# A change to a kernel

A Trainium2 kernel in raw Bass. Each change is traced through the code before it is run; then its result is given, and at the end why.

## The inputs

From the reference program:

~~~python
D_MODEL = 1024
BATCH = 1
SEQ = 512
DEPTH = 1
RET_HEADS = 4
RET_DK = 64
RET_DV = 128
RET_CHUNK = 128
DSA_HEADS = 8
DSA_KV_HEADS = 2
DSA_HD = 64
IDX_HEADS = 8
IDX_HD = 64
TOPK_MAX = 256
Q_BLOCK = 128
N_EXPERTS = 32
TOP_K = 4
D_EXPERT = D_MODEL
SWIGLU_LIMIT = 7.0
SWIGLU_ALPHA = 1.702
MOE_BLOCK = 128
EPS = 1e-6
RET_W = RET_HEADS * RET_DV
DSA_W = DSA_HEADS * DSA_HD
MIX_W = RET_W + DSA_W
IN_SPLITS = (RET_HEADS * RET_DK,
             RET_HEADS * RET_DK,
             RET_W,
             RET_W,
             DSA_HEADS * DSA_HD,
             DSA_KV_HEADS * DSA_HD,
             DSA_KV_HEADS * DSA_HD,
             IDX_HEADS * IDX_HD,
             IDX_HD,
             IDX_HEADS)
IN_COLS = sum(IN_SPLITS)
kernel_name = 'hybrid_retention_dsa_moe_layer'
_drawn_inputs = setup_inputs
def setup_inputs(seed: int = 0) -> dict:
    key = jax.random.key(seed)
    ks = jax.random.split(key, 16)
    f32 = jnp.float32
    def nrm(k, shape, scale):
        return jax.random.normal(k, shape, f32) * scale
    return {
        'x': nrm(ks[0], (BATCH, SEQ, D_MODEL), 1.0),
        'c': nrm(ks[1], (BATCH, D_MODEL), 1.0),
        'ada_w': nrm(ks[2], (DEPTH, D_MODEL, 6 * D_MODEL), 0.5 * D_MODEL ** -0.5),
        'ada_b': nrm(ks[3], (DEPTH, 6 * D_MODEL), 0.02),
        'norm1_g': 1.0 + nrm(ks[4], (DEPTH, D_MODEL), 0.02),
        'w_in': nrm(ks[5], (DEPTH, D_MODEL, IN_COLS), D_MODEL ** -0.5),
        'mix_scale': 1.0 + nrm(ks[6], (DEPTH, MIX_W), 0.02),
        'w_o': nrm(ks[7], (DEPTH, MIX_W, D_MODEL), MIX_W ** -0.5),
        'norm2_g': 1.0 + nrm(ks[8], (DEPTH, D_MODEL), 0.02),
        'router_w': nrm(ks[9], (DEPTH, D_MODEL, N_EXPERTS), D_MODEL ** -0.5),
        'router_b': nrm(ks[10], (DEPTH, N_EXPERTS), 0.01),
        'w_gu': nrm(ks[11], (DEPTH, N_EXPERTS, D_MODEL, 2 * D_EXPERT), D_MODEL ** -0.5),
        'b_gu': nrm(ks[12], (DEPTH, N_EXPERTS, 2 * D_EXPERT), 0.01),
        'w_down': nrm(ks[13], (DEPTH, N_EXPERTS, D_EXPERT, D_MODEL), D_EXPERT ** -0.5),
        'b_down': nrm(ks[14], (DEPTH, N_EXPERTS, D_MODEL), 0.01),
        'final_g': 1.0 + nrm(ks[15], (D_MODEL,), 0.02),
    }
def setup_inputs(seed=0):
    import zlib
    import numpy as np
    out = dict(_drawn_inputs(seed))
    spreads = {}
    factors = {'norm1_g': 3.105,
     'mix_scale': 6.937,
     'norm2_g': 11.527,
     'router_b': 21.462,
     'b_gu': 43.538,
     'b_down': 180.167,
     'final_g': 22.802}
    for name, (base, spread) in spreads.items():
        noise = np.random.default_rng([zlib.crc32(name.encode()), seed]).standard_normal(out[name].shape)
        drawn = base * np.exp(spread * noise) if base else spread * noise
        out[name] = __import__('jax').numpy.asarray(drawn.astype(out[name].dtype))
    for name, factor in factors.items():
        out[name] = (out[name] * factor).astype(out[name].dtype)
    return out
~~~

## The kernel

This version passes the check below. Parts that the changes do not touch are left out, as marked.

~~~python
import math
from contextlib import ExitStack
import numpy as np
import concourse.bass as bass
from concourse import mybir
ALU = mybir.AluOpType
ACT = mybir.ActivationFunctionType
AX = mybir.AxisListType
F32 = mybir.dt.float32
F32R = mybir.dt.float32r
BF16 = mybir.dt.bfloat16
I32 = mybir.dt.int32
U32 = mybir.dt.uint32
P = 128
D = 1024
S = 512
T = S // P
KD = D // P
EPS = 1e-6
RH, RDV = 4, 128
AH, AG, HD = 8, 2, 64
IH = 8
N_SEL = min(256, S // 4)
E = 32
# ... lines 25 to 30 left out
OVER = (S * K) // (CAP + 1)
ITEMS = E + OVER
# ... lines 33 to 42 left out
GU, DN = 8, 4
CHUNKS = GU + DN
PARTS = 4
# ... lines 46 to 77 left out
def build(nc, x, c, ada_w, ada_b, norm1_g, w_in, mix_scale, w_o, norm2_g, router_w, router_b,
# ... lines 79 to 83 left out
    xn2_dram = nc.dram_tensor("xn2_rows", (S, D), F32, kind="Internal").ap()
    g_dram = nc.dram_tensor("g_rows", (2, D), F32, kind="Internal").ap()
    sum_dram = nc.dram_tensor("sum_rows", (S, D), F32, kind="Internal").ap()
# ... lines 87 to 90 left out
    with ctx:
        def sb(name, shape, dt=F32):
            return ctx.enter_context(nc.sbuf_tensor(name, shape, dt))
        def sem(name):
            return ctx.enter_context(nc.semaphore(name))
        banks = ctx.enter_context(nc.psum_tensor("bank", [P, 4096], F32))
        bank = [banks[:, 512 * i:512 * i + 512] for i in range(8)]
        ring = sb("ring", [P, SLOTS * SLOT])
        xs = sb("xs", [P, T, D])
# ... lines 100 to 102 left out
        def view(at, *dims):
            n = int(np.prod(dims))
            assert at + n <= AREA, (at, dims)
            v = area[:, at:at + n]
            if len(dims) == 2:
                v = v.rearrange("p (a b) -> p a b", a=dims[0])
            if len(dims) == 3:
                v = v.rearrange("p (a b c) -> p a b c", a=dims[0], b=dims[1])
            return v
# ... lines 112 to 123 left out
        xn = view(3072, T, D)
# ... lines 125 to 138 left out
        g_row = view(17408, D)
        tmp = view(7168, 512)
        xn2 = view(0, T, D)
        rw = view(4096, KD, E)
        lgt = view(4352, T, E)
        isq = view(11264, 2 * K, P)
        isl = view(12288, 2 * K, P)
        first_slots = view(7680, T, P)
        first_rank = view(8192, T)
        zeros = view(8256, S // 2).bitcast(BF16)
        xg = view(16384, D)
        xgT = view(4608, KD, P)
        uc = view(11264, D)
        ys = view(12288, D)
        sg = view(13312, D)
        act = view(17408, D)
        g2_row = view(9216, D)
# ... lines 156 to 161 stand in the diff
        future = sb("future", [P, S])
        iota_p = dist[:, 0:P]
        after = dist[:, P:2 * P]
        vec_in = view(0, P)[0:72, :]
        eid = sb("eid", [P, 1])
        tok4 = sb("tok4", [P, T * K])
        epsc = sb("epsc", [P, 1])
        vecT = sb("vecT", [P, 72])
        cs = sb("cs", [P, KD])
        csig = sb("csig", [P, KD])
        sc_c = sb("sc_c", [P, KD])
        modA = sb("modA", [P, 16])
        modB = sb("modB", [P, 16])
        a1 = sb("a1", [P, KD])
        a2 = sb("a2", [P, KD])
        ss = sb("ss", [P, 16])
# ... lines 178 to 183 stand in the diff
        q_scale = sb("q_scale", [P, 4])
        rb = sb("rb", [P, E])
        top8 = sb("top8", [P, T, 8])
        idx8 = sb("idx8", [P, T, 8], U32)
        idxf = sb("idxf", [P, T * K])
        dgate = sb("dgate", [P, T, K])
        gates = sb("gates", [P, T, K])
        rank = sb("rank", [P, T * K])
        blk = sb("blk", [P, T * K])
        flag = sb("flag", [P, 1])
        pos = sb("pos", [P, 1])
        sel16 = sb("sel16", [P, 16])
        over_i = sb("over_i", [1, 17], I32)
        gidx = sb("gidx", [P, 1], U32)
        sidx = sb("sidx", [P, 1], U32)
# ... lines 199 to 223 left out
        gate = future[:, 65:66]
        aidx = future[:, 66:67].bitcast(U32)
# ... lines 226 to 228 left out
        dst_i, tok_i = routes[:, 1632:1680].bitcast(I32), routes[:, 1680:1736].bitcast(I32)
# ... lines 230 to 234 left out
        hi_ready, lo_ready, chunk_used = sem("hi_ready"), sem("lo_ready"), sem("chunk_used")
# ... lines 236 to 263 left out
        x2_ready, xn2_ready, xn2_stored = sem("x2_ready"), sem("xn2_ready"), sem("xn2_stored")
        router_in = sem("router_in")
        hot_ready = sem("hot_ready")
        places_ready, places_used = sem("places_ready"), sem("places_used")
        table_in, table_full = sem("table_in"), sem("table_full")
        lists_ready = sem("lists_ready")
        first_ready, zeros_ready = sem("first_ready"), sem("zeros_ready")
        gate_diff, gate_exp = sem("gate_diff"), sem("gate_exp")
        tables_ready, bias_in, bias_stored = sem("tables_ready"), sem("bias_in"), sem("bias_stored")
        gidx_ready, gathered = sem("gidx_ready"), sem("gathered")
        sidx_ready, scattered = sem("sidx_ready"), sem("scattered")
        g_rows_in, d_rows_in = sem("g_rows_in"), sem("d_rows_in")
        xt_full, xt_taken, at_full = sem("xt_full"), sem("xt_taken"), sem("at_full")
        ahi_ready, alo_ready = sem("ahi_ready"), sem("alo_ready")
# ... lines 278 to 283 stand in the diff
        last_root, out_ready, out_done = sem("last_root"), sem("out_ready"), sem("out_done")
        def slot(n):
            s = n % SLOTS
            return ring[:, s * SLOT:(s + 1) * SLOT]
        def wcols(n, width=256):
            return slot(n)[:, 0:KD * width].rearrange("p (k n) -> p k n", k=KD)
        def w_half(h):
            if h < 2:
                return wcols(LOAD_W[0], 136)[:, :, 128 * h:128 + 8 * h]
            return wcols(LOAD_W[h // 2])[:, :, (h % 2) * P:(h % 2 + 1) * P]
        def split_half(parts, h):
            width = 8 if h == 1 else P
            return parts[:, h % AHEAD, 0:KD * width].rearrange("p (k n) -> p k n", k=KD)
        def raw(s):
# ... lines 298 to 317 left out
        class Opening:
            def __init__(self, i):
                self.i, self.n0 = i, CHUNKS * i
            def at(self, c):
                return self.n0 + c
# ... lines 323 to 327 left out
        class Later:
            def __init__(self, i):
                self.i = i
            def at(self, c):
                return self.i * CHUNKS + (c - DN)
            def raw_slot(self, c):
                return c % SLOTS
            def landed(self, c):
                s = c % SLOTS
                return raw_in[s], self.i * 32 + 16 * (c // SLOTS + (1 if s >= 4 else 0))
        def rows_of(t):
            rows = ring[:, t * K * D:(t + 1) * K * D] if t < T - 1 else ring_more[:]
            return rows.rearrange("p (k d) -> p k d", k=K)
        def half_cols(n):
            return slice((n % 2) * 512, (n % 2) * 512 + 512)
        block = ctx.enter_context(nc.Block())
        @block.sync
        def _(sp):
# ... lines 346 to 350 left out
            for t in range(T):
                sp.dma_start(xs[:, t, :], x[t * P:(t + 1) * P, :]).then_inc(x_in[t], 16)
# ... lines 353 to 415 left out
            def opening(i, e):
                period = Opening(i)
                for c in range(GU):
                    if c == 6:
                        if i == 0:
                            sp.wait_ge(bias_stored, 32)
                        else:
                            sp.wait_ge(chunk_used, period.at(0) - (CHUNKS - 1))
# ... lines 424 to 433 left out
            def steady(i, e, e_before):
                period = Later(i)
                for c in range(GU):
                    raw_free(period, c)
                    gu_chunk(period, c, e)
                    if c == 4:
                        up_bias(e)
                    if c == 6:
                        down_bias(e_before)
                for q in range(DN):
                    raw_free(period, GU + q)
                    down_chunk(period, GU + q, q, e_before)
            def closing(i, e_before):
                period = Later(i)
                for q in range(DN):
                    raw_free(period, q)
                    down_chunk(period, q, q, e_before)
                sp.wait_ge(chunk_used, period.at(0) - (DN - 1))
                down_bias(e_before)
            sp.wait_ge(act_taken, A_RV + 2 * T)
            for g in range(4):
                rows = slice(32 * g, 32 * g + 32)
# ... lines 456 to 458 left out
            with sp.Fori(1, E) as i:
                steady(i, i, i - 1)
            closing(E, E - 1)
            sp.wait_ge(tables_ready, 1)
            n_over = sp.value_load(over_i[0:1, 16:17], min_val=0, max_val=OVER)
            with sp.If(n_over > 0):
                e_first = sp.value_load(over_i[0:1, 0:1], min_val=0, max_val=E - 1)
                opening(E, e_first)
                with sp.Fori(E + 1, ITEMS) as i:
                    e = sp.value_load(over_i[0:1, bass.ds(i - E, 1)], min_val=0, max_val=E - 1)
                    e_before = sp.value_load(over_i[0:1, bass.ds(i - (E + 1), 1)], min_val=0, max_val=E - 1)
                    steady(i, e, e_before)
                e_last = sp.value_load(over_i[0:1, OVER - 1:OVER], min_val=0, max_val=E - 1)
                closing(ITEMS, e_last)
            sp.wait_ge(all_scattered, 1)
            for t in range(T):
                sp.dma_start(xs[:, t, :], sum_dram[t * P:(t + 1) * P, :]).then_inc(y_in[t], 16)
            for n in range(2 * T):
                t, cols = n // 2, half_cols(n)
                sp.wait_ge(out_ready, n + 1)
                sp.dma_start(out[t * P:(t + 1) * P, cols], xs[:, t, cols]).then_inc(out_done, 16)
            sp.wait_ge(out_done, 16 * 2 * T)
        @block.gpsimd
        def _(pool):
            steps = [0]
            def done(ins):
                steps[0] += 1
                ins.then_inc(pool_step, 1)
                pool.wait_ge(pool_step, steps[0])
# ... lines 488 to 490 left out
            done(nc.gpsimd.affine_select(out=ident[:], in_=ones[:], compare_op=ALU.is_equal, fill=0.0, base=0,
# ... lines 492 to 507 left out
            for g in range(4):
                at = (2 * D, 2 * D + 512, 5 * D, 5 * D + 512)[g]
# ... lines 510 to 519 left out
            done(nc.gpsimd.affine_select(out=after, in_=ones[:], compare_op=ALU.is_gt, fill=0.0, base=0,
                                         pattern=[[1, P]], channel_multiplier=-1))
            done(nc.gpsimd.iota(iota_p, pattern=[[1, P]], base=0, channel_multiplier=0,
                                allow_small_or_imprecise_dtypes=True))
            done(nc.gpsimd.memset(gate, 0.0))
# ... lines 525 to 539 left out
            done(nc.gpsimd.tensor_scalar(b_raw[64:128, 0:512], b_raw[64:128, 0:512], 1.0, None, ALU.add))
# ... lines 541 to 548 left out
            pool.dma_start(g2_row, g_dram[1].partition_broadcast(P)).then_inc(last_rows_in, 16)
            pool.dma_start(fg_row, final_g.partition_broadcast(P)).then_inc(last_rows_in, 16)
            for t in range(T):
# ... lines 552 to 554 left out
                pool.dma_start(sum_dram[t * P:(t + 1) * P, :], xs[:, t, :]).then_inc(sum_stored, 16)
            pool.wait_ge(xn2_stored, 16 * T)
            last_token, last_row = pool.to_reg(S - 1), pool.to_reg(S * K - 1)
            def gather():
                pool.indirect_dma_start(out=xg, out_offset=None, in_=xn2_dram,
                                        in_offset=bass.IndirectOffsetOnAxis(ap=gidx[:, 0:1], axis=0),
                                        bounds_check=last_token, oob_is_err=False).then_inc(gathered, 16)
            done(nc.gpsimd.memset(tok_i[:, 48:56], 0))
            def take_rows(nxt):
                pool.tensor_copy(gidx[:].bitcast(I32), tok_i[:, nxt]).then_inc(gidx_ready, 1)
                pool.wait_ge(gidx_ready, 1)
                gather()
                pool.sem_clear(gidx_ready)
            pool.wait_ge(lists_ready, 1)
            take_rows(slice(1, 2))
            def bring(i, after):
# ... lines 571 to 586 stand in the diff
                                        out_offset=bass.IndirectOffsetOnAxis(ap=aidx[:, 0:1], axis=0),
                                        in_=ys, in_offset=None, bounds_check=last_token, oob_is_err=False,
                                        compute_op=ALU.add).then_inc(scattered, 16)
# ... lines 590 to 606 stand in the diff
            pool.wait_ge(gates_stored, 16)
            pool.wait_ge(sum_stored, 16 * T)
# ... lines 609 to 622 stand in the diff
            def done(ins):
                steps[0] += 1
                ins.then_inc(act_step, 1)
                a.wait_ge(act_step, steps[0])
            def copy(dst, src, scale=1.0):
                return nc.scalar.activation(dst, src, ACT.Copy, scale=scale)
            def affine(dst, src, scale, bias):
                return nc.scalar.activation(dst, src, ACT.Identity, scale=scale, bias=bias)
            a.wait_ge(small_in, 16 * 5)
            nc.scalar.activation(csig[:], cs[:], ACT.Sigmoid).then_inc(csig_ready, 1)
            for t in range(T):
                a.wait_ge(x_in[t], 16)
                done(nc.scalar.activation(xn[:, t, :], xs[:, t, :], ACT.Square, accum_out=ss[:, t:t + 1]))
            a.wait_ge(consts_ready, 1)
            copy(nmax[:, 0, 0:1], ident[:, 0:1]).then_inc(y_ready, 1)
            nc.scalar.activation(rt[:, 0:T], ss[:, 0:T], ACT.Sqrt, scale=1.0 / D, bias=epsc[:]).then_inc(rms_root, 1)
            a.wait_ge(rms_inv, 1)
            for t in range(T):
                copy(xn[:, t, :], xs[:, t, :], ri[:, t:t + 1]).then_inc(xn_ready, 1)
# ... lines 642 to 775 left out
            def normal(t):
                a.wait_ge(x2_ready, 2 * t + 2)
                done(nc.scalar.activation(xn2[:, t, :], xs[:, t, :], ACT.Square, accum_out=ss[:, t:t + 1]))
                nc.scalar.activation(rt[:, t:t + 1], ss[:, t:t + 1], ACT.Sqrt, scale=1.0 / D,
                                     bias=epsc[:]).then_inc(rms_root, 1)
                a.wait_ge(rms_inv, 2 + t)
                copy(xn2[:, t, :], xs[:, t, :], ri[:, t:t + 1]).then_inc(xn2_ready, 1)
# ... lines 783 to 792 left out
            def hi(period, c):
                a.wait_ge(*period.landed(c))
                if period.i is not first or c >= PARTS:
                    a.wait_ge(chunk_used, period.at(c) - (PARTS - 1))
# ... lines 797 to 823 left out
            def glu(i, full):
                a.wait_ge(chunk_used, full)
                nc.scalar.activation(sg, banks[:, 0:1024], ACT.Gelu_apprx_sigmoid).then_inc(glu_ready, 1)
            def opening(i):
                period, after = Opening(i), Later(i + 1)
                for c in range(PARTS, GU):
                    hi(period, c)
                glu(i, period.at(GU))
                x_parts(i + 1)
                for c in range(PARTS):
                    hi(after, c)
            def steady(i):
                period, after = Later(i), Later(i + 1)
                act_parts(i)
                for c in range(PARTS, CHUNKS):
                    hi(period, c)
                glu(i, period.at(GU))
                x_parts(i + 1)
                for c in range(PARTS):
                    hi(after, c)
            def closing(i):
                act_parts(i)
# ... lines 846 to 849 left out
            nc.scalar.activation(gates[:], dgate[:], ACT.Exp).then_inc(gate_exp, 1)
            opening(0)
            a.wait_ge(tables_ready, 1)
            with a.Fori(1, E) as i:
                steady(i)
            closing(E)
            first = None
            n_over = a.value_load(over_i[0:1, 16:17], min_val=0, max_val=OVER)
            with a.If(n_over > 0):
                for c in range(PARTS):
                    hi(Opening(E), c)
                opening(E)
                with a.Fori(E + 1, ITEMS) as i:
                    steady(i)
# ... lines 864 to 870 stand in the diff
        @block.tensor
        def _(pe):
            def free(j):
                if j >= 3:
                    pe.wait_ge(act_taken, j - 2)
            def dfree(j):
                if j > D_["o31"]:
                    pe.wait_ge(dve_taken, j - 1)
                elif j >= 3 and j != D_RG + T - 1:
                    pe.wait_ge(dve_taken, j - 2)
            def have(n):
                pe.wait_ge(landed[n % SLOTS], 16 * (n // SLOTS + 1))
            pe.wait_ge(consts_ready, 1)
            pe.wait_ge(small_in, 16 * 5)
# ... lines 885 to 949 left out
            for n in range(3 * IH):
                t, h = 1 + n // IH, n % IH
                lo = HD * (h % 2)
                if n >= 4:
                    pe.wait_ge(score_taken, n - 3)
                pe.matmul(bank[3 + n % 4][:, 0:(t + 1) * P], iqT[lo:lo + HD, h // 2, t * P:(t + 1) * P],
                          ikT[lo:lo + HD, 0:(t + 1) * P], start=True, stop=True).then_inc(score_full, 1)
# ... lines 957 to 972 left out
            def by_token(o, h, t):
                pair, rows = slice(h % AHEAD, h % AHEAD + 2), slice(t * P, (t + 1) * P)
                for k in range(KD):
                    kk = slice(k * P, (k + 1) * P)
# ... lines 977 to 998 left out
            def ret_scores(h):
                lo = HD * (h % 2)
                for m in range(T):
                    j = D_RS + h * T + m
                    dfree(j)
                    pe.matmul(dbank(j)[:, 0:RS_W[m]], rkT[lo:lo + HD, h // 2, m * P:(m + 1) * P],
                              rqT[lo:lo + HD, h // 2, m * P:S], start=True, stop=True).then_inc(dve_full, 1)
# ... lines 1006 to 1025 left out
            def logits(i):
                q, t = divmod(i, T)
                for b in range(2):
# ... lines 1029 to 1031 left out
                    lo = HD * b
                    pe.matmul(bank[u % 4][:, 0:(t + 1) * P], aqT[lo:lo + HD, q, t * P:(t + 1) * P],
                              akT[lo:lo + HD, 0:(t + 1) * P], start=True, stop=True).then_inc(logits_full, 1)
# ... lines 1035 to 1110 left out
            def counts(t):
                j = D_[f"c{t}"]
                dfree(j)
                for u in range(t + 1):
                    pe.wait_ge(hot_ready, u + 1)
                    mm = pe.matmul(dbank(j)[:, 0:E], after if u == t else ones[:], hot32[:, u, :],
# ... lines 1117 to 1171 left out
            def table_summed():
                pe.wait_ge(table_in, 2)
                pe.matmul(bank[5][:, P:P + 1], after, flag[:], start=True, stop=True).then_inc(table_full, 1)
# ... lines 1175 to 1200 left out
            def gate_up(period):
# ... lines 1202 to 1207 left out
                for b in range(4):
                    rows = slice(32 * b, 32 * b + 3)
                    pe.matmul(bank[b][:], ones_b[rows, :], bias_g[rows, :], start=True, stop=False)
                for c in range(GU):
                    pe.wait_ge(lo_ready, period.at(c) + 1)
                    for b in range(4):
                        cols = slice(b * 512, b * 512 + 512)
                        hi, lo = e_hi[:, c % PARTS, cols], e_lo[c % PARTS][:, cols]
                        pe.matmul(bank[b][:], x_hi[:, c, :], hi, start=False, stop=False)
                        pe.matmul(bank[b][:], x_hi[:, c, :], lo, start=False, stop=False)
                        mm = pe.matmul(bank[b][:], x_lo[:, c, :], hi, start=False, stop=(c == GU - 1))
                    mm.then_inc(chunk_used, 1)
                    if i is 0:
                        beside_first(c)
            def down(period, c0):
                i = period.i
                pe.wait_ge(d_rows_in, i * 64)
                pe.wait_ge(y_ready, i)
# ... lines 1226 to 1228 left out
                for n in range(DN):
                    c = c0 + n
                    pe.wait_ge(lo_ready, period.at(c) + 1)
                    for k in range(2):
                        kk = 2 * n + k
                        for q in range(2):
                            cols = slice(k * D + q * 512, k * D + q * 512 + 512)
                            hi, lo = e_hi[:, c % PARTS, cols], e_lo[c % PARTS][:, cols]
                            pe.matmul(bank[4 + q][:], act_hi[:, kk, :], hi, start=False, stop=False)
                            pe.matmul(bank[4 + q][:], act_hi[:, kk, :], lo, start=False, stop=False)
                            mm = pe.matmul(bank[4 + q][:], act_lo[:, kk, :], hi, start=False, stop=(kk == KD - 1))
                    mm.then_inc(chunk_used, 1)
# ... lines 1241 to 1249 left out
            def steady(i):
                period = Later(i)
                pe.wait_ge(act_ready, i)
                act_turn(i, 0)
                act_turn(i, 1)
                gate_up(period)
                pe.wait_ge(gathered, i * 16 + 16)
                for half in range(2):
                    pe.wait_ge(alo_ready, i * 2 + (half - 1))
                    x_turn(i + 1, half)
                down(period, GU)
            def closing(i):
                pe.wait_ge(act_ready, i)
                act_turn(i, 0)
                act_turn(i, 1)
                down(Later(i), 0)
            opening(0)
            pe.wait_ge(tables_ready, 1)
            with pe.Fori(1, E) as i:
                steady(i)
            closing(E)
            n_over = pe.value_load(over_i[0:1, 16:17], min_val=0, max_val=OVER)
            with pe.If(n_over > 0):
                opening(E)
# ... lines 1274 to 1279 stand in the diff
            def done(ins):
                steps[0] += 1
                ins.then_inc(dve_step, 1)
                v.wait_ge(dve_step, steps[0])
            tt, ts, stt = nc.vector.tensor_tensor, nc.vector.tensor_scalar, nc.vector.scalar_tensor_tensor
            v.wait_ge(csig_ready, 1)
            tt(sc_c[:], cs[:], csig[:], ALU.mult).then_inc(silu_ready, 1)
            v.wait_ge(rms_root, 1)
            nc.vector.reciprocal(ri[:, 0:T], rt[:, 0:T]).then_inc(rms_inv, 1)
            def w_lo_part(h):
                v.wait_ge(w_hi_ready, h + 1)
                tt(split_half(w_lo, h), w_half(h), split_half(w_hi, h).bitcast(F32),
                   ALU.subtract).then_inc(w_lo_ready, 1)
# ... lines 1293 to 1296 left out
            done(tt(modA[:].rearrange("p (g j) -> p g j", g=4),
                    bank[0].rearrange("p (j g r) -> p g j r", j=4, r=32)[:, :, :, 0],
                    vecT[:, 0:16].rearrange("p (g j) -> p g j", g=4), ALU.add))
            stt(out=a1[:], in0=modA[:, 8:16], scalar=1.0, in1=vecT[:, 48:56], op0=ALU.add,
                op1=ALU.mult).then_inc(affine_ready, 1)
            v.wait_ge(affine_ready, 1)
            w_lo_part(0)
            for k in range(KD):
                if k == 2:
                    w_lo_part(1)
                if k < H_DVE:
                    v.wait_ge(act_taken, A_HT + k + 1)
                    ts(h_whole[k], hbank(k)[:], a1[:, k:k + 1], modA[:, k:k + 1], ALU.mult,
                       ALU.add).then_inc(h_copied, 1)
# ... lines 1311 to 1313 left out
                tt(h_lo[:, k, :], h_whole[k], h_hi[:, k, :].bitcast(F32), ALU.subtract).then_inc(h_lo_ready, 1)
            for h in range(2, 10):
                w_lo_part(h)
            for n in range(3 * IH):
# ... lines 1318 to 1321 left out
                stt(out=o, in0=rel[:, n % 3, 0:w], scalar=iw[:, t, h:h + 1],
                    in1=future[:, S - w:S] if h == 0 else o, op0=ALU.mult, op1=ALU.add).then_inc(rel_added, 1)
                v.wait_ge(rel_added, n + 1)
            def lo(period, c):
                v.wait_ge(hi_ready, period.at(c) + 1)
                tt(e_lo[c % PARTS][:], raw(period.raw_slot(c)), e_hi[:, c % PARTS, :].bitcast(F32),
                   ALU.subtract).then_inc(lo_ready, 1)
            def x_rest(i):
                for half in range(2):
                    v.wait_ge(xhi_ready, i * 2 + (half + 1))
                    at = slice(4 * half, 4 * half + 4)
                    tt(x_lo[:, at, :], xgT[:, at, :], x_hi[:, at, :].bitcast(F32), ALU.subtract).then_inc(xlo_ready, 1)
            def act_rest(i):
                for half in range(2):
                    v.wait_ge(ahi_ready, i * 2 + (half - 1))
                    at = slice(4 * half, 4 * half + 4)
                    tt(act_lo[:, at, :], bank[6 + half].rearrange("p (k n) -> p k n", k=4),
                       act_hi[:, at, :].bitcast(F32), ALU.subtract).then_inc(alo_ready, 1)
            for t in range(1, T):
                w = (t + 1) * P
                o = score[:, SC_AT[t]:SC_AT[t] + w]
                for r in range(N_SEL // 8):
# ... lines 1344 to 1347 left out
                    done(nc.vector.max(mx8[:], cur))
                    if t == T - 1 and r == 0:
                        nc.vector.match_replace(work[:, 0:w], mx8[:], cur, TAKEN).then_inc(scores_read, 1)
                        v.wait_ge(scores_read, 1)
                    else:
                        done(nc.vector.match_replace(work[:, 0:w], mx8[:], cur, TAKEN))
                done(ts(work[:, 0:w], work[:, 0:w], -2.0e38, UNSEEN, ALU.is_ge, ALU.mult))
                done(tt(neg[:, NEG_AT[t]:NEG_AT[t] + w], work[:, 0:w], dist[:, S - w:S], ALU.add))
            done(ts(work[:, 0:P], future[:, 384:512], 0.0, UNSEEN, ALU.is_lt, ALU.mult))
            done(tt(neg[:, 0:P], work[:, 0:P], dist[:, 384:512], ALU.add))
            for t in range(T):
                v.wait_ge(rgsig_ready, t + 1)
                tt(rgs[:, t, :], dbank(D_RG + t)[:], rsig[:, t, :], ALU.mult).then_inc(dve_taken, 1)
            def gate_rows():
                v.wait_ge(g_bias_in, 64)
                v.wait_ge(mrow_ready, 3)
                for half in range(2):
                    at = slice(64 * half, 64 * half + 64)
                    tt(g_vals[at, :], mrow[at, half, :], g_vals[at, :], ALU.add).then_inc(g_ready, 1)
            v.wait_ge(decay_ready, RH)
            for h in range(RH):
# ... lines 1369 to 1372 left out
                for m in range(T):
                    j = D_RS + h * T + m
                    v.wait_ge(dve_full, j + 1)
                    tt(rs[:, h % 2, RS_AT[m]:RS_AT[m] + RS_W[m]], dbank(j)[:, 0:RS_W[m]],
                       decay[:, h, 0:RS_W[m]], ALU.mult).then_inc(dve_taken, 1)
            def biased(i):
# ... lines 1379 to 1382 left out
                for b, h in enumerate(PAIRS[q]):
                    u = 2 * i + b
                    v.wait_ge(logits_full, u + 1)
                    nc.vector.tensor_tensor_reduce(out=pr[:, i % 4, b, 0:w], in0=bank[u % 4][:, 0:w],
                                                   in1=neg[:, NEG_AT[t]:NEG_AT[t] + w], scale=-SLOPE[h], scalar=3.0e38,
                                                   op0=ALU.add, op1=ALU.min,
                                                   accum_out=nmax[:, i % 4, b:b + 1]).then_inc(logits_taken, 1)
            def normalised(i):
# ... lines 1391 to 1394 left out
                for b in range(2):
                    p = pr[:, i % 4, b, 0:w]
                    ts(p, p, pinv[:, i % 4, b:b + 1], None, ALU.mult).then_inc(norm_ready, 1)
            v.wait_ge(act_taken, A_M1 + 1)
            done(tt(modB[:], modB[:], vecT[:, 24:40], ALU.add))
            stt(out=a2[:], in0=modB[:, 8:16], scalar=1.0, in1=vecT[:, 56:64], op0=ALU.add,
                op1=ALU.mult).then_inc(affine_ready, 1)
            v.wait_ge(g_stored, 64)
            v.wait_ge(ro_full, RH)
            for i in range(STEPS + TURN_LAG):
# ... lines 1405 to 1409 left out
                for r in range(2 * (i - RET_FROM), 2 * (i - RET_FROM) + 2):
                    if 0 <= r < T * RH:
                        o = rgs[:, r // RH, (r % RH) * P:(r % RH + 1) * P]
                        stt(out=o, in0=ro[:, r // RH, r % RH, :], scalar=ri[:, r:r + 1], in1=o,
                            op0=ALU.mult, op1=ALU.mult).then_inc(ret_ready, 1)
# ... lines 1415 to 1417 left out
            def residual(t, q):
                j = D_[f"o{t}{q}"]
                o = xs[:, t, q * 512:(q + 1) * 512]
                v.wait_ge(dve_full, j + 1)
                tt(tmp, dbank(j)[:], g_row[:, q * 512:(q + 1) * 512], ALU.mult).then_inc(dve_taken, 1)
                v.wait_ge(dve_taken, j + 1)
                tt(o, o, tmp, ALU.add).then_inc(x2_ready, 1)
# ... lines 1425 to 1428 left out
            def choose(t):
                j = D_[f"l{t}"]
                v.wait_ge(dve_full, j + 1)
                tt(lgt[:, t, :], dbank(j)[:, 0:E], rb[:], ALU.add).then_inc(dve_taken, 1)
# ... lines 1433 to 1437 left out
                done(tt(o, iota_p[:, 0:E].unsqueeze(1).broadcast_to((P, K, E)),
                        idxf[:, t * K:(t + 1) * K].unsqueeze(2).broadcast_to((P, K, E)), ALU.is_equal))
                nc.vector.tensor_reduce(hot32[:, t, :], o.rearrange("p k e -> p e k"), AX.X,
                                        ALU.add).then_inc(hot_ready, 1)
            def place(t):
                c4 = slice(t * K, (t + 1) * K)
                j = D_[f"c{t}"]
                v.wait_ge(dve_full, j + 1)
                tt(hotC, hot[:, c4, :], dbank(j)[:, 0:E].unsqueeze(1).broadcast_to((P, K, E)),
                   ALU.mult).then_inc(dve_taken, 1)
                v.wait_ge(dve_taken, j + 1)
                done(nc.vector.tensor_reduce(rank[:, c4], hotC, AX.X, ALU.add))
                done(ts(blk[:, c4], rank[:, c4], float(CAP), None, ALU.is_ge))
                for b in range(2, BLOCKS):
                    done(stt(out=blk[:, c4], in0=rank[:, c4], scalar=float(CAP * b), in1=blk[:, c4], op0=ALU.is_ge,
                             op1=ALU.add))
                done(stt(out=rank[:, c4], in0=blk[:, c4], scalar=-float(CAP), in1=rank[:, c4], op0=ALU.mult,
                         op1=ALU.add))
                done(stt(out=blk[:, c4], in0=blk[:, c4], scalar=float(E), in1=idxf[:, c4], op0=ALU.mult,
                         op1=ALU.add))
# ... lines 1458 to 1460 left out
                tt(isq[:, at:at + K, :], iota_p.unsqueeze(1).broadcast_to((P, K, P)),
                   blk[:, c4].unsqueeze(2).broadcast_to((P, K, P)), ALU.is_equal)
                for k in range(K):
                    n = t * K + k
                    last = ts(isl[:, at + k, :], iota_p, rank[:, n:n + 1], tok4[:, n:n + 1], ALU.is_equal, ALU.mult)
                last.then_inc(places_ready, 1)
            def first_places(t):
                done(nc.vector.tensor_copy(first_rank[:, t:t + 1], dbank(D_[f"c{t}"])[:, 0:1]))
                ts(first_slots[:, t, :], iota_p, first_rank[:, t:t + 1], hot32[:, t, 0:1], ALU.is_equal,
                   ALU.mult).then_inc(first_ready, 1)
# ... lines 1471 to 1482 left out
            lo(Opening(0), 0)
# ... lines 1484 to 1488 left out
            lo(Opening(0), 1)
# ... lines 1490 to 1501 left out
            tt(dgate[:], top8[:, :, 0:K], top8[:, :, 0:1].broadcast_to((P, T, K)), ALU.subtract).then_inc(gate_diff, 1)
            x_rest(0)
            v.wait_ge(xn2_stored, 16 * T)
            lo(Opening(0), 2)
            place(3)
            lo(Opening(0), 3)
# ... lines 1508 to 1510 left out
            def lists(at, end):
                r = slice(at, end)
                done(ts(empty[:, r], dstf[:, r], 0.0, float(8 * S), ALU.is_equal, ALU.mult))
                done(stt(out=dstf[:, r], in0=dstf[:, r], scalar=-1.0, in1=empty[:, r], op0=ALU.add, op1=ALU.add))
                done(nc.vector.tensor_copy(dst_i[:, r], dstf[:, r]))
                return ts(tok_i[:, r], dst_i[:, r], 2, None, ALU.arith_shift_right)
            done(nc.vector.tensor_copy(dstf[:, 0:E], tabT[:, 0:E]))
            lists(0, E).then_inc(lists_ready, 1)
            lo(Opening(0), 4)
            lo(Opening(0), 5)
# ... lines 1521 to 1523 left out
            done(ts(flag[:], pos[:], 0.0, None, ALU.is_gt))
            nc.vector.memset(flag[0:E, :], 0.0).then_inc(table_in, 1)
            lo(Opening(0), 6)
            v.wait_ge(table_full, 2)
            done(nc.vector.tensor_copy(pos[:], bank[5][:, P:P + 1]))
            ts(sel16[:], iota_p[:, 0:16], pos[:, 0:1], flag[:, 0:1], ALU.is_equal, ALU.mult).then_inc(table_in, 1)
            lo(Opening(0), 7)
            v.wait_ge(gate_exp, 1)
            done(nc.vector.tensor_reduce(ss[:, 0:T], gates[:], AX.X, ALU.add))
            done(nc.vector.reciprocal(ri[:, 0:T], ss[:, 0:T]))
            tt(gates[:], gates[:], ri[:, 0:T].unsqueeze(2).broadcast_to((P, T, K)), ALU.mult).then_inc(gates_ready, 1)
            v.wait_ge(table_full, 3)
            done(nc.vector.tensor_copy(dstf[:, E:48], bank[4][:, 0:16]))
            done(nc.vector.tensor_copy(over_i[:], bank[4][0:1, 32:49]))
            lists(E, 48).then_inc(tables_ready, 1)
            v.wait_ge(last_rows_in, 32)
            def clip(i, full):
                v.wait_ge(chunk_used, full)
                ts(uc, banks[:, 1024:2048], LIMIT + 1.0, 1.0 - LIMIT, ALU.min, ALU.max).then_inc(up_ready, 1)
            def swiglu(i):
# ... lines 1544 to 1554 stand in the diff
                period, after = Opening(i), Later(i + 1)
                for c in range(PARTS if i else GU, GU):
                    lo(period, c)
                clip(i, period.at(GU))
                swiglu(i)
# ... lines 1560 to 1566 stand in the diff
                act_rest(i)
                for c in range(6, CHUNKS - 1):
                    lo(period, c)
                clip(i, period.at(GU))
                lo(period, CHUNKS - 1)
                swiglu(i)
# ... lines 1573 to 1595 stand in the diff
                for n in (2 * t, 2 * t + 1):
# ... lines 1597 to 1604 stand in the diff
def kernel(**inputs):
    import concourse.bacc as bacc
    from concourse.bass_utils import run_bass_kernel_spmd as run
    nc = bacc.Bacc("TRN2", target_bir_lowering=False, num_devices=1)
    arrays, args = {}, []
    for name in _INS:
        a = np.ascontiguousarray(inputs[name])
        arrays[f"in_{name}"] = a
        args.append(nc.dram_tensor(f"in_{name}", a.shape, mybir.dt.from_np(a.dtype), kind="ExternalInput").ap())
    for i, (shape, dtype) in enumerate(_OUTS):
        args.append(nc.dram_tensor(f"out_{i}", shape, mybir.dt.from_np(np.dtype(dtype)),
                                   kind="ExternalOutput").ap())
    build(nc, *args)
    r = run(nc, [arrays], core_ids=[0])
    return r.results[0]["out_0"]
~~~

## The check

Each version is built for the chip and then run in the instruction-level simulator with its race detector on. The run must end, and the outputs must be finite and agree with the reference within bounds. A version can fail by a data race, a semaphore race, a deadlock, NaN or inf, wrong values, a read of memory that it has not written, or a refusal by the build. The simulator fills memory that was never written with NaN and refuses most reads of bytes that still belong to an earlier tile.

## Change 1, to the kernel above

~~~diff
--- before.py
+++ after.py
@@ -156,6 +156,7 @@
         fg_row = view(10240, D)
         bias_g, bias_d = view(14336, 256).bitcast(BF16), view(14592, 512).bitcast(BF16)
         ones_b = view(15104, P // 2).bitcast(BF16)
+        ys_last, tok_hot = view(7712, D), view(15200, T, P)
         ident = sb("ident", [P, P])
         ones = sb("ones", [P, P])
         dist = sb("dist", [P, S])
@@ -178,6 +179,7 @@
         rt = sb("rt", [P, 16])
         ri = sb("ri", [P, 16])
         mx8 = sb("mx8", [P, 8])
+        token = mx8[:, 0:T + 1]
         nmax = sb("nmax", [P, 4, 2])
         psum_ = sb("psum_", [P, 4, 2])
         pinv = sb("pinv", [P, 4, 2])
@@ -278,6 +280,7 @@
         up_ready, glu_ready, act_ready, y_ready = sem("up_ready"), sem("glu_ready"), sem("act_ready"), sem("y_ready")
         all_scattered = sem("all_scattered")
         last_rows_in = sem("last_rows_in")
+        tok_ready, last_full, sum_ready = sem("tok_ready"), sem("last_full"), sem("sum_ready")
         y_in = [sem(f"y_in{t}") for t in range(T)]
         gates_ready, gates_stored, gate_in = sem("gates_ready"), sem("gates_stored"), sem("gate_in")
         sum_stored, aidx_ready = sem("sum_stored"), sem("aidx_ready")
@@ -571,16 +574,18 @@
                 pool.wait_ge(xt_full, i * 2 + 4)
                 pool.wait_ge(gathered, i * 16 + 16)
                 take_rows(after)
-            def store(i, before):
+            def bring_gates(i, before):
                 pool.tensor_copy(sidx[:].bitcast(I32), dst_i[:, before]).then_inc(sidx_ready, 1)
                 pool.wait_ge(sidx_ready, 1)
                 pool.indirect_dma_start(out=gate, out_offset=None, in_=gate_dram,
                                         in_offset=bass.IndirectOffsetOnAxis(ap=sidx[:, 0:1], axis=0),
                                         bounds_check=last_row, oob_is_err=False).then_inc(gate_in, 16)
                 pool.sem_clear(sidx_ready)
+            def store(i, before, kept):
+                bring_gates(i, before)
                 pool.wait_ge(y_ready, i + 1)
                 if i is not 1:
-                    pool.wait_ge(scattered, (i - 1) * 16)
+                    pool.wait_ge(scattered, (i - (1 + kept)) * 16)
                 pool.tensor_copy(aidx.bitcast(I32), tok_i[:, before]).then_inc(aidx_ready, 1)
                 pool.wait_ge(aidx_ready, 1)
                 pool.indirect_dma_start(out=sum_dram,
@@ -590,17 +595,17 @@
                 pool.sem_clear(aidx_ready)
             def opening(i):
                 bring(i, slice(i + 2, i + 3))
-            def steady(i):
+            def steady(i, kept=0):
                 if i is 1:
                     bring(1, slice(3, 4))
-                    store(1, slice(0, 1))
+                    store(1, slice(0, 1), kept)
                     return
                 after, before = pool.snap(i + 2), pool.snap(i - 1)
                 bring(i, bass.ds(after, 1))
-                store(i, bass.ds(before, 1))
+                store(i, bass.ds(before, 1), kept)
             def closing(i):
-                store(i, slice(i - 1, i))
-                pool.wait_ge(scattered, i * 16)
+                store(i, slice(i - 1, i), 1)
+                pool.wait_ge(scattered, (i - 1) * 16)
             opening(0)
             pool.wait_ge(gates_ready, 1)
             pool.dma_start(gate_dram.rearrange("(t p k) o -> p t (k o)", t=T, k=K), gates[:]).then_inc(gates_stored, 16)
@@ -609,14 +614,15 @@
             steady(1)
             with pool.Fori(2, E) as i:
                 steady(i)
-            closing(E)
+            bring_gates(E, slice(E - 1, E))
             n_over = pool.value_load(over_i[0:1, 16:17], min_val=0, max_val=OVER)
             with pool.If(n_over > 0):
                 opening(E)
                 with pool.Fori(E + 1, ITEMS) as i:
-                    steady(i)
+                    steady(i, 1)
                 closing(ITEMS)
-            nc.gpsimd.memset(sidx[:], 0).then_inc(all_scattered, 1)
+            pool.wait_ge(scattered, (E - 1) * 16)
+            nc.gpsimd.memset(aidx, 0).then_inc(all_scattered, 1)
         @block.scalar
         def _(a):
             steps = [0]
@@ -864,7 +870,7 @@
                 closing(ITEMS)
             nc.scalar.activation(nmax[:, 0, 0:1], epsc[:], ACT.Sqrt)
             for t in range(T):
-                a.wait_ge(y_in[t], 16)
+                a.wait_ge(sum_ready, 2 * t + 2)
                 done(nc.scalar.activation(rows_of(t)[:, 1, :], xs[:, t, :], ACT.Square, accum_out=ss[:, t:t + 1]))
                 nc.scalar.activation(rt[:, t:t + 1], ss[:, t:t + 1], ACT.Sqrt, scale=1.0 / D,
                                      bias=epsc[:]).then_inc(last_root, 1)
@@ -1274,6 +1280,12 @@
                 with pe.Fori(E + 1, ITEMS) as i:
                     steady(i)
                 closing(ITEMS)
+                pe.wait_ge(y_ready, ITEMS + 1)
+            pe.wait_ge(tok_ready, T)
+            pe.wait_ge(y_ready, E + 1)
+            for n in range(2 * T):
+                pe.matmul(bank[n][:], tok_hot[:, n // 2, :], ys_last[:, half_cols(n)], start=True,
+                          stop=True).then_inc(last_full, 1)
         @block.vector
         def _(v):
             steps = [0]
@@ -1544,11 +1556,11 @@
                 v.wait_ge(up_ready, i + 1)
                 v.wait_ge(glu_ready, i + 1)
                 stt(out=act, in0=sg, scalar=GLU_TOP, in1=uc, op0=ALU.min, op1=ALU.mult).then_inc(act_ready, 1)
-            def rows_out(i, full):
+            def rows_out(i, full, kept=0):
                 v.wait_ge(chunk_used, full)
                 v.wait_ge(gate_in, i * 16)
                 if i is not 1:
-                    v.wait_ge(scattered, (i - 1) * 16)
+                    v.wait_ge(scattered, (i - (1 + kept)) * 16)
                 stt(out=ys, in0=banks[:, 2048:3072], scalar=gate, in1=g2_row, op0=ALU.mult,
                     op1=ALU.mult).then_inc(y_ready, 1)
             def opening(i):
@@ -1560,7 +1572,7 @@
                 x_rest(i + 1)
                 for c in range(PARTS):
                     lo(after, c)
-            def steady(i):
+            def steady(i, kept=0):
                 period, after = Later(i), Later(i + 1)
                 lo(period, 4)
                 lo(period, 5)
@@ -1573,23 +1585,58 @@
                 x_rest(i + 1)
                 for c in range(PARTS):
                     lo(after, c)
-                rows_out(i, i * CHUNKS + 8)
+                rows_out(i, i * CHUNKS + 8, kept)
             def closing(i):
                 act_rest(i)
-                rows_out(i, i * CHUNKS)
+                rows_out(i, i * CHUNKS, 1)
+            def slot_tokens():
+                done(nc.vector.tensor_copy(token[:, T:T + 1], tok_i[:, E - 1:E]))
+                for t in range(T):
+                    done(ts(token[:, t:t + 1], token[:, T:T + 1], -float(P * t), None, ALU.add))
+                    ts(tok_hot[:, t, :], iota_p, token[:, t:t + 1], None, ALU.is_equal).then_inc(tok_ready, 1)
+            def rows_kept(i):
+                v.wait_ge(chunk_used, i * CHUNKS)
+                v.wait_ge(gate_in, i * 16)
+                stt(out=ys_last, in0=banks[:, 2048:3072], scalar=gate, in1=g2_row, op0=ALU.mult,
+                    op1=ALU.mult).then_inc(y_ready, 1)
+            def last_steady(i):
+                period, after = Later(i), Later(i + 1)
+                lo(period, 4)
+                lo(period, 5)
+                act_rest(i)
+                for c in range(6, CHUNKS - 1):
+                    lo(period, c)
+                clip(i, period.at(GU))
+                lo(period, CHUNKS - 1)
+                swiglu(i)
+                x_rest(i + 1)
+                lo(after, 0)
+                lo(after, 1)
+                rows_out(i, i * CHUNKS + 8)
+                act_rest(i + 1)
+                lo(after, 2)
+                lo(after, 3)
             opening(0)
             steady(1)
-            with v.Fori(2, E) as i:
+            with v.Fori(2, E - 1) as i:
                 steady(i)
-            closing(E)
+            last_steady(E - 1)
+            slot_tokens()
+            rows_kept(E)
             n_over = v.value_load(over_i[0:1, 16:17], min_val=0, max_val=OVER)
             with v.If(n_over > 0):
                 for c in range(PARTS):
                     lo(Opening(E), c)
                 opening(E)
                 with v.Fori(E + 1, ITEMS) as i:
-                    steady(i)
+                    steady(i, 1)
                 closing(ITEMS)
+            def add_last(t):
+                v.wait_ge(y_in[t], 16)
+                for n in (2 * t, 2 * t + 1):
+                    o = xs[:, t, half_cols(n)]
+                    v.wait_ge(last_full, n + 1)
+                    tt(o, o, bank[n][:], ALU.add).then_inc(sum_ready, 1)
             def final(t):
                 v.wait_ge(last_root, t + 1)
                 done(nc.vector.reciprocal(ri[:, t:t + 1], rt[:, t:t + 1]))
@@ -1597,8 +1644,14 @@
                     o = xs[:, t, half_cols(n)]
                     stt(out=o, in0=o, scalar=ri[:, t:t + 1], in1=fg_row[:, half_cols(n)], op0=ALU.mult,
                         op1=ALU.mult).then_inc(out_ready, 1)
-            for t in range(T):
-                final(t)
+            add_last(0)
+            add_last(1)
+            final(0)
+            add_last(2)
+            final(1)
+            add_last(3)
+            final(2)
+            final(3)
 _INS = ["x", "c", "ada_w", "ada_b", "norm1_g", "w_in", "mix_scale", "w_o", "norm2_g", "router_w",
         "router_b", "w_gu", "b_gu", "w_down", "b_down", "final_g"]
 _OUTS = [((1, S, D), "float32")]
~~~

### Trace

1. Hunks in order.
 - New views: `ys_last` at area columns 7712..8736 and `tok_hot` at 15200..15712. `token` is `mx8[:, 0:5]`. New semaphores: `tok_ready`, `last_full`, `sum_ready`.
 - Pool: `bring_gates` is split out of `store`, `kept` shifts the `scattered` counts, item E only brings its gates, and the final memset moves from `sidx` to `aidx` behind `wait_ge(scattered, (E - 1) * 16)`.
 - Scalar: the wait on `y_in[t]` becomes `sum_ready >= 2t+2`.
 - PE: a `y_ready` wait is added in the overflow branch, then eight matmuls into banks 0..7.
 - Vector: `kept` on `rows_out`, plus `slot_tokens`, `rows_kept`, `last_steady(31)`, `add_last`, and interleaved finals.

2. Chunk counts. `Later(i).at(c)` is 12i+c-4. Opening(0) uses 8 chunks and steady(i) ends at 12i+8. So steady(31) ends at 380 and closing(32) at 384. `rows_out(31, 380)` and `rows_kept` waiting on 32*12 = 384 match. `v.Fori(2, E - 1)` covers 2..30 and `last_steady(31)` supplies 31, so no period is lost.

3. Can `last_steady` deadlock? After `x_rest(32)` come `lo(after,0)`, `lo(after,1)`, `rows_out(31)`, `act_rest(32)`, `lo(after,2)`, `lo(after,3)`. `rows_out(31)` needs PE's down(31), whose chunks 8..11 were all given earlier, and `y_ready` 31 from rows_out(30). It also needs `gate_in` 496: the pool's bring(31) waits `xt_full` 66, and x_turn(32) precedes down(31) on PE. `act_rest(32)` waits `ahi_ready` 63 and 64. Scalar reaches act_parts(32) after `hi(after,3)`, at(3)=383, which waits `chunk_used` 380, already met. PE's closing act_turn needs `act_ready` 32, given by swiglu(31). None of these needs `lo(after,2)` or `lo(after,3)`. The body of act_turn is left out; x_rest(32), which would free banks 6 and 7, is already issued. No cycle appears.

4. Does `act_rest(32)` overwrite `act_lo` under down(31)? `v.wait_ge(chunk_used, full)` with 380 precedes it in `rows_out(31)`, so the last reader has completed. The move after `rows_out` is what makes it safe.

5. Scatter counts. Stores 1..31 give 31*16 = 496 = (E-1)*16, the value the pool awaits. With overflow, the first store is i=33 and awaits (33-2)*16 = 496. After it the count is 512 = (i-1)*16. At i=34 the wait is 512. Closing(ITEMS) awaits (ITEMS-1)*16, exactly all the scatters. `rows_out(33, kept=1)` waits 496, the last reader of `ys`. `gate_in` still rises once per item, because `bring_gates(E)` brings it to 512, as `rows_kept` demands.

6. Is `gate` overwritten too soon? `bring_gates(32)` follows store(31), which waited `y_ready` 32, so rows_out(31) has read it. `bring_gates(33)` lacks a direct wait for `rows_kept`. The pool first passes bring(33), waiting `xt_full` 70, from PE steady(33) after its gate_up. That needs `lo_ready` increments from Vector instructions behind `rows_kept`, and the Vector queue is strict FIFO. The same chain covers `sidx`, since `rows_kept` waited for `gate_in`.

7. Why `aidx` at the end? The gate DMA of item 32 may still be reading `sidx`. The memset writes column 66 of `future` while that DMA writes column 65, so the bytes are disjoint. The scatter that read `aidx` is complete at 496, or at closing's higher count. A GpSimd write to SBUF is legal.

8. Are the one-hots right? `lists` gives an empty slot dst 0-1+4096 = 4095 and token 1023. Subtracting 0, 128, 256 and 384 leaves at least 639, never equal to iota 0..127, so its row is zero. A real token 300 gives 44 at t=2 and 300, 172, -84 elsewhere: one match. `token` is written under `done` before each use as a pointer scalar. `mx8` was last used in the top-k search by Vector itself. `tok_hot[:, t, :]` is [slot, token], so `lhsT.T @ rhs` sums `ys_last` rows into token rows, bank n holding t=n//2 and half n%2. All operands are fp32, and 512 columns fill one bank.

9. Could an empty slot put NaN into that sum, where the scatter dropped it? `gate` is memset to 0.0 and afterwards holds old finite gates on skipped rows. The product is likely zero times a finite number.

10. PSUM reuse. Banks 4 and 5 are read by `rows_kept`; PE waits `y_ready` 33 (one scalar increment plus 32 from Vector). With overflow, `rows_out(ITEMS)` reads them and `pe.wait_ge(y_ready, ITEMS + 1)` covers it. Banks 0..3 were read by clip and gelu before `act_ready`. Banks 6 and 7 were read by act_parts, then act_rest, before the rows output. In `add_last`, bank n is read after `last_full` n+1 while PE writes only higher banks. One PSUM input per Vector instruction is legal; the Trainium skill's page on PSUM limits it to one, and bank-level separation avoids a collision.

11. `all_scattered` now fires before item 32 finishes, so SP loads `xs` while PE may still run closing. `xs` readers in the printed code (the first Square and copy, normal, residual, the sum stores with `sum_stored`) are long done. Whether a left-out weight part aliases `xs` cannot be seen. `sum_dram` is read only after every scatter completed. The later scalar write into `rows_of(t)` touches `ring` (for t = 3, `ring_more`); it waits `sum_ready`, hence `last_full`, hence `y_ready` 33 or ITEMS+1, so the ring's users are done.

12. The tail. add(0), add(1), final(0): final(0) waits `last_root` 1, scalar needs `sum_ready` 2, given by add(0). For t=3, add(3) gives 8, then final(2) and final(3) follow. Every need is issued before its wait. `final` reads `xs` after its own engine's add through `sum_ready`, scalar and `last_root`, so completion is established. Vector's in-place add waits `y_in[t]` 16 for the DMA.

13. Areas. 7712..8736 overlaps `first_slots`, `first_rank` and `zeros`, all opening-period data in the printed lines; it ends before `g2_row` at 9216. 15200..15712 lies after `ones_b` (ends 15168) and before `xg` at 16384. The operand halves `x_hi`, `x_lo`, `act_hi`, `act_lo` are placed in left-out lines, and PE reads of `zeros` are also unseen. In the no-overflow path all chunks are used before `ys_last` is written; `tok_hot` is written after `chunk_used` 380 but possibly under closing.

14. Weighing. Counts, banks, aliases in print and the tail all close. The riskiest new access is `bring_gates(33)` rewriting `gate`, closed by `pool.wait_ge(xt_full, i * 2 + 4)` behind Vector's in-order `lo_ready`. The remaining doubt is the unseen placement of the two new views and anything aliasing `xs`. The forecast is that the version passes.

Verdict before the run: it passes the check (chance of passing: 82 in 100).

### Result

The version passed the check.

## Why change 1 passed

A near version failed with a data race:

~~~text
RaceCondition: Single-core race (core 0)
WRITE(sidx) without proper synchronization with prior op READ(sidx) that updates gate_in to 512, but this WRITE only waited on gate_in >= 496.
Prior Instruction I-889 :  PL DMACopy wait:S[sidx_ready]>=1 out=[dt.float32@future_set+65:[[512, 128], [1, 1]]] in=[dt.float32@gate_rows_set:[[1, 2048], [1, 1]], dt.uint32@sidx_set:[[1, 128], [1, 1]], R[Pool_val_2047_798]] queue=qPoolDynamic mode=Copy oob_is_err=False cce_op=AluOpType.bypass single_packet=False ant_dge_precooked=False  update:S[gate_in]+=16
Current Instruction I-892 :  PL Memset out=[dt.uint32@sidx_set:[[1, 128], [1, 1]]] mode=Const constant=0  update:S[scattered]+=16
~~~

From that version to this one:

~~~diff
--- before.py
+++ after.py
@@ -582,9 +582,9 @@
                                         bounds_check=last_row, oob_is_err=False).then_inc(gate_in, 16)
                 pool.sem_clear(sidx_ready)
-            def store(i, before):
+            def store(i, before, kept):
                 bring_gates(i, before)
                 pool.wait_ge(y_ready, i + 1)
                 if i is not 1:
-                    pool.wait_ge(scattered, (i - 1) * 16)
+                    pool.wait_ge(scattered, (i - (1 + kept)) * 16)
                 pool.tensor_copy(aidx.bitcast(I32), tok_i[:, before]).then_inc(aidx_ready, 1)
                 pool.wait_ge(aidx_ready, 1)
@@ -596,15 +596,15 @@
             def opening(i):
                 bring(i, slice(i + 2, i + 3))
-            def steady(i):
+            def steady(i, kept=0):
                 if i is 1:
                     bring(1, slice(3, 4))
-                    store(1, slice(0, 1))
+                    store(1, slice(0, 1), kept)
                     return
                 after, before = pool.snap(i + 2), pool.snap(i - 1)
                 bring(i, bass.ds(after, 1))
-                store(i, bass.ds(before, 1))
+                store(i, bass.ds(before, 1), kept)
             def closing(i):
-                store(i, slice(i - 1, i))
-                pool.wait_ge(scattered, i * 16)
+                store(i, slice(i - 1, i), 1)
+                pool.wait_ge(scattered, (i - 1) * 16)
             opening(0)
             pool.wait_ge(gates_ready, 1)
@@ -616,13 +616,12 @@
                 steady(i)
             bring_gates(E, slice(E - 1, E))
-            pool.wait_ge(scattered, (E - 1) * 16)
-            nc.gpsimd.memset(sidx[:], 0).then_inc(scattered, 16)
             n_over = pool.value_load(over_i[0:1, 16:17], min_val=0, max_val=OVER)
             with pool.If(n_over > 0):
                 opening(E)
                 with pool.Fori(E + 1, ITEMS) as i:
-                    steady(i)
+                    steady(i, 1)
                 closing(ITEMS)
-            nc.gpsimd.memset(sidx[:], 0).then_inc(all_scattered, 1)
+            pool.wait_ge(scattered, (E - 1) * 16)
+            nc.gpsimd.memset(aidx, 0).then_inc(all_scattered, 1)
         @block.scalar
         def _(a):
@@ -1558,9 +1557,9 @@
                 v.wait_ge(glu_ready, i + 1)
                 stt(out=act, in0=sg, scalar=GLU_TOP, in1=uc, op0=ALU.min, op1=ALU.mult).then_inc(act_ready, 1)
-            def rows_out(i, full):
+            def rows_out(i, full, kept=0):
                 v.wait_ge(chunk_used, full)
                 v.wait_ge(gate_in, i * 16)
                 if i is not 1:
-                    v.wait_ge(scattered, (i - 1) * 16)
+                    v.wait_ge(scattered, (i - (1 + kept)) * 16)
                 stt(out=ys, in0=banks[:, 2048:3072], scalar=gate, in1=g2_row, op0=ALU.mult,
                     op1=ALU.mult).then_inc(y_ready, 1)
@@ -1574,5 +1573,5 @@
                 for c in range(PARTS):
                     lo(after, c)
-            def steady(i):
+            def steady(i, kept=0):
                 period, after = Later(i), Later(i + 1)
                 lo(period, 4)
@@ -1587,8 +1586,8 @@
                 for c in range(PARTS):
                     lo(after, c)
-                rows_out(i, i * CHUNKS + 8)
+                rows_out(i, i * CHUNKS + 8, kept)
             def closing(i):
                 act_rest(i)
-                rows_out(i, i * CHUNKS)
+                rows_out(i, i * CHUNKS, 1)
             def slot_tokens():
                 done(nc.vector.tensor_copy(token[:, T:T + 1], tok_i[:, E - 1:E]))
@@ -1631,5 +1630,5 @@
                 opening(E)
                 with v.Fori(E + 1, ITEMS) as i:
-                    steady(i)
+                    steady(i, 1)
                 closing(ITEMS)
             def add_last(t):
~~~

The place that could most easily break is the reuse of `sidx` after `bring_gates(E, slice(E - 1, E))`. Its DMA reads `sidx` for item 32 and announces completion only by raising `gate_in` to 512, and the Pool has no wait that covers 512 before the near version's memset.

The near version then ran `nc.gpsimd.memset(sidx[:], 0).then_inc(scattered, 16)` after waiting only for 496 on `scattered`. The message names I-892, a WRITE of `sidx`, against I-889, the DMACopy reading it: it "only waited on gate_in >= 496". The 496 is likely inherited through `y_ready`, since `rows_out(31)` waits `gate_in` 31*16.

This version drops that memset. Its 16 stood in for the scatter that item 32 no longer makes, so `kept` lowers the later `scattered` waits by one item: item 33 waits (33-2)*16 = 496. The last signal writes `aidx`, column 66 of `future`. Its last reader without overflow is scatter 31, complete at `pool.wait_ge(scattered, (E - 1) * 16)`. With overflow, `closing(ITEMS)` first waits (ITEMS-1)*16.

The deciding rule, from the message and the Trainium skill's DMA page, is that an index-driven DMA's index operand is free only at its full completion count. In the kernel before the change, `closing(E)` waited for `y_ready`, which depended on `gate_in` 512, before its memset.

On a chip. No chip run of this version is shown, and a pass in the simulator leaves that open.

The trace in hindsight. The forecast was right. Step 7 decided it: item 32's gate DMA "may still be reading `sidx`", while `aidx` is free at 496. Step 5's counts, recounted, hold: 31 scatters give 496, and item 33 brings 512.

Two remarks in the trace are false, though neither changes the verdict. Step 4 credits a move of `act_rest(32)` after `rows_out(31)`, but `closing(E)` already ran it there; what moved behind it is `lo(after, 2)` and `lo(after, 3)`. Step 3 says that `x_rest(32)` would free banks 6 and 7, but the printed `x_rest` reads `xgT` and `x_hi` and touches no bank. Step 14 ranked `bring_gates(33)` as the riskiest access, though the near run broke at a memset of `sidx`, the buffer that step 7 treats.

Steps 3, 11 and 13 rested partly on left-out lines: act_turn, aliases of `xs`, and the placement of `x_hi`, `act_hi` and their partners. The pass settles these for the path that was simulated. Whether that run entered `n_over > 0` is not printed, so the overflow counts rest on the arithmetic. Step 9's argument about NaN in empty slots was partly a guess; the pass shows no NaN reached the output.

To carry over. When a change splits an index-driven DMA from the compute wait that used to follow it, find for every later write of the index buffer the wait that reaches that DMA's own full count. If a dummy increment goes, recount each wait on its semaphore.
